# A change to a kernel

A Trainium2 kernel in Tile for eight cores. Each change is traced through the code before it is run; then its result is given, and at the end why.

## The inputs

From the reference program:

~~~python
D_MODEL = 2048
BATCH = 1
SEQ = 256
DEPTH = 1
N_MEM = 256
MLSTM_WIDTH = D_MODEL // 2
MLSTM_HEADS = 4
MLSTM_HEAD_DIM = MLSTM_WIDTH // MLSTM_HEADS
MLSTM_CHUNK = 64
CONV_WIDTH = 4
ATTN_WIDTH = D_MODEL - MLSTM_WIDTH
ATTN_HEAD_DIM = 128
ATTN_HEADS = ATTN_WIDTH // ATTN_HEAD_DIM
DILATED_PATTERNS = ((128, 1), (512, 4), (2048, 16))
ATTN_BLOCK = 128
REL_BUCKETS = 32
REL_MAX_DISTANCE = 2048
XATTN_HEADS = 4
XATTN_HEAD_DIM = D_MODEL // XATTN_HEADS
FFN_HIDDEN = -(-8 * D_MODEL // (3 * 256)) * 256
DEEPNORM_ALPHA = (2 * DEPTH) ** 0.25
DEEPNORM_BETA = (8 * DEPTH) ** -0.25
LN_EPS = 1e-5
IN_SPLITS = (MLSTM_WIDTH, MLSTM_WIDTH, MLSTM_WIDTH, MLSTM_WIDTH, MLSTM_HEADS, MLSTM_HEADS,
             ATTN_WIDTH, ATTN_WIDTH, ATTN_WIDTH)
IN_WIDTH = sum(IN_SPLITS)
kernel_name = "hymba_mlstm_dilated_attn_deepnorm"
_drawn_inputs = setup_float32
def setup_float32(seed: int = 0) -> dict:
    key = jax.random.key(0)
    ks = jax.random.split(key, 24)
    nrm = lambda k, shape, scale: jax.random.normal(k, shape, jnp.float32) * scale
    beta = DEEPNORM_BETA
    col_scales = (1.0, 1.0, beta, 1.0, 1.0, 1.0, 1.0, 1.0, beta)
    col_scale = jnp.concatenate([jnp.full((n,), s, jnp.float32) for n, s in zip(IN_SPLITS, col_scales)])
    x = nrm(ks[0], (BATCH, SEQ, D_MODEL), 1.0)
    mem = nrm(ks[1], (BATCH, N_MEM, D_MODEL), 1.0)
    w_in = nrm(ks[2], (DEPTH, D_MODEL, IN_WIDTH), D_MODEL ** -0.5) * col_scale
    forget_init = jnp.tile(jnp.linspace(3.0, 6.0, MLSTM_HEADS, dtype=jnp.float32)[None], (DEPTH, 1))
    gate_b = jnp.concatenate([nrm(ks[3], (DEPTH, MLSTM_HEADS), 0.1),
                              forget_init + nrm(ks[4], (DEPTH, MLSTM_HEADS), 0.1)], axis=-1)
    conv_w = nrm(ks[5], (DEPTH, CONV_WIDTH, 2 * MLSTM_WIDTH), CONV_WIDTH ** -0.5)
    conv_b = nrm(ks[6], (DEPTH, 2 * MLSTM_WIDTH), 0.02)
    mh_g = 1.0 + nrm(ks[7], (DEPTH, MLSTM_WIDTH), 0.02)
    rel_bias = nrm(ks[8], (REL_BUCKETS, ATTN_HEADS), 0.5)
    w_out = nrm(ks[9], (DEPTH, D_MODEL, D_MODEL), D_MODEL ** -0.5) * beta
    xq = nrm(ks[10], (DEPTH, D_MODEL, D_MODEL), D_MODEL ** -0.5)
    xk = nrm(ks[11], (DEPTH, D_MODEL, D_MODEL), D_MODEL ** -0.5)
    xv = nrm(ks[12], (DEPTH, D_MODEL, D_MODEL), D_MODEL ** -0.5) * beta
    xo = nrm(ks[13], (DEPTH, D_MODEL, D_MODEL), D_MODEL ** -0.5) * beta
    w1 = nrm(ks[14], (DEPTH, D_MODEL, FFN_HIDDEN), D_MODEL ** -0.5)
    w3 = nrm(ks[15], (DEPTH, D_MODEL, FFN_HIDDEN), D_MODEL ** -0.5)
    w2 = nrm(ks[16], (DEPTH, FFN_HIDDEN, D_MODEL), FFN_HIDDEN ** -0.5) * beta
    ln_g = 1.0 + nrm(ks[17], (DEPTH, 3, D_MODEL), 0.02)
    ln_b = nrm(ks[18], (DEPTH, 3, D_MODEL), 0.02)
    return {"x": x, "mem": mem, "w_in": w_in, "gate_b": gate_b, "conv_w": conv_w, "conv_b": conv_b,
            "mh_g": mh_g, "rel_bias": rel_bias, "w_out": w_out, "xq": xq, "xk": xk, "xv": xv,
            "xo": xo, "w1": w1, "w3": w3, "w2": w2, "ln_g": ln_g, "ln_b": ln_b}
def setup_float32(seed=0):
    import zlib
    import numpy as np
    out = dict(_drawn_inputs(seed))
    spreads = {}
    factors = {'conv_b': 8.0, 'mh_g': 8.0, 'rel_bias': 3.089}
    for name, (base, spread) in spreads.items():
        noise = np.random.default_rng([zlib.crc32(name.encode()), seed]).standard_normal(out[name].shape)
        drawn = base * np.exp(spread * noise) if base else spread * noise
        out[name] = __import__('jax').numpy.asarray(drawn.astype(out[name].dtype))
    for name, factor in factors.items():
        out[name] = (out[name] * factor).astype(out[name].dtype)
    return out
def setup_inputs():
    return {k: jnp.asarray(v).astype(jnp.bfloat16) for k, v in setup_float32(0).items()}
~~~

## The kernel

This version passes the check below. Parts that the changes do not touch are left out, as marked.

~~~python
import math
import numpy as np
import ml_dtypes
from concourse import bass, mybir
from concourse.libnrt import PhysicalAddress, get_dma_mask_from_physical, logical_to_physical_core_id
BF = mybir.dt.bfloat16
F32 = mybir.dt.float32
ALU = mybir.AluOpType
ACT = mybir.ActivationFunctionType
AX = mybir.AxisListType
ALPHA = 2.0 ** 0.25
EPS = 1e-5
GROUPS = [list(range(8))]
ALL8 = ("core_a", "core_b", "hbm")
def input_shard_spec():
    return {
        "rel_bias": (None, ALL8),
        "w_out": (None, None, ALL8),
        "xk": (None, None, ALL8),
        "xv": (None, None, ALL8),
        "xo": (None, None, ALL8),
        "w1": (None, None, ALL8),
        "w3": (None, None, ALL8),
        "w2": (None, ALL8, None),
    }
def _buckets():
    d = np.arange(256)
    f = np.maximum(d, 1).astype(np.float32)
    lb = 16 + (np.log(f / np.float32(16)) / np.float32(math.log(128.0)) * np.float32(16)).astype(np.int32)
    return np.where(d < 16, d, np.minimum(lb, 31))
def _tables():
# ... lines 32 to 47 left out
    anti = ident[::-1].copy()
    hi = maskln.astype(ml_dtypes.bfloat16)
    lo = (maskln - hi.astype(np.float32)).astype(ml_dtypes.bfloat16)
    bfc = np.concatenate([ident, anti, tri], axis=1).astype(ml_dtypes.bfloat16)
    return np.concatenate([hi, lo], axis=1), bfc, onehot.astype(ml_dtypes.bfloat16)
def kernel(tc, ins, outs):
    nc = tc.nc
    out = outs[0]
    pid = nc.partition_id()
    hd = pid // 2
    jj = pid % 2
    mask_np, bfc_np, onehot_np = _tables()
    mask_d = nc.inline_tensor(mask_np, name="c_mask")
    bfc_d = nc.inline_tensor(bfc_np, name="c_bf")
    onehot_d = nc.inline_tensor(onehot_np, name="c_onehot")
    wrow_d = nc.dram_tensor("wrow_scratch", [1, 384], BF)
    from contextlib import ExitStack
    with ExitStack() as es:
        sb = es.enter_context(tc.sbuf_pool(name="sb", bufs=1))
        big = es.enter_context(tc.sbuf_pool(name="big", bufs=1))
        wk = es.enter_context(tc.sbuf_pool(name="wk", bufs=2))
        pacc = es.enter_context(tc.psum_pool(name="pacc", bufs=3))
        ptp = es.enter_context(tc.psum_pool(name="ptp", bufs=2))
        pst = es.enter_context(tc.psum_pool(name="pst", bufs=2))
        pkv = es.enter_context(tc.psum_pool(name="pkv", bufs=1))
        def kvs(shape, dt=F32):
            return pkv.tile(shape, dt, name="kv", tag="kv")
        def acc(shape, dt=F32):
            return pacc.tile(shape, dt, name="acc", tag="acc")
        def tps(shape, dt=BF):
            return ptp.tile(shape, dt, name="tp", tag="tp")
        def sps(shape, dt=F32):
            return pst.tile(shape, dt, name="st", tag="st")
        kP = sb.tile([128, 2, 2, 256], BF, name="kP")
        vP = sb.tile([128, 2, 2, 256], BF, name="vP")
        bufP = [sb.tile([128, 2048], BF, name=f"bufP{H}") for H in range(2)]
        bufQ = [sb.tile([128, 2048], BF, name=f"bufQ{H}") for H in range(2)]
        bufF = sb.tile([128, 4096], BF, name="bufF")
        stB = [sb.tile([8, 256], F32, name=f"stB{H}") for H in range(2)]
        rG = sb.tile([128, 4], F32, name="rG")
        yAll = [b[:].rearrange("p (r f) -> p r f", r=8) for b in bufQ]
        x1All = [b[:].rearrange("p (r k t) -> p r k t", r=8, k=2) for b in bufP]
        x2All = x1All
        oAll = [b[:].rearrange("p (r d t) -> p r d t", r=8, d=4) for b in bufQ]
        a2a = [b[:].rearrange("p (r f) -> p r f", r=8) for b in bufQ]
        fin = [bufF[:, H * 2048:(H + 1) * 2048].rearrange("p (r f) -> p r f", r=8) for H in range(2)]
        rM = bufF[:, 0:2316]
        shared = [t[:] for t in (kP, vP, bufF, rG, *bufP, *bufQ, *stB)]
        names = ["m0", "m1", "m2", "m3", "m4", "k", "v"]
        names += [f"{n}{H}" for n in ("y", "s0", "x1", "o", "s1", "x2", "a", "f") for H in range(2)]
        cc = es.enter_context(tc.collective(replica_groups=GROUPS, shared_outs=shared, sems=len(names)))
        sem_of = dict(zip(names, cc.sems))
        def gather(key, dst, src, pattern):
            inc = cc.remote_dma_broadcast_einops(dst, src, remote_sem=sem_of[key], repeat=pattern)
            cc.wait_inc(sem_of[key], inc, acquire=[dst])
        def pair_send(key, moves, acquire, to_self=False):
            sem = sem_of[key]
            incs = set()
            for arm in tc.SwitchCoreId([mybir.EngineType.Pool], n=128):
                rank = arm.logical % 8
                inc = 0
                for to in (rank ^ 1, rank) if to_self else (rank ^ 1,):
                    phys = logical_to_physical_core_id(arm.logical - rank + to, arm.node_id_4)
                    pa = PhysicalAddress.from_phys(phys, node_id=arm.node_id_4)
                    mask = get_dma_mask_from_physical(int(arm) % 128, phys)
                    for dst, src in moves(rank % 2):
                        cc.remote_dma(dst, src, remote_sem=sem, pid=pa.pnc, routing_id=pa.rid, dma_engine_mask=mask)
                        inc += bin(mask).count("1")
                incs.add(inc)
            (inc,) = incs
            cc.wait_inc(sem, inc, acquire=acquire)
        x_d = ins["x"][0]
        mem_d = ins["mem"][0]
        wi = ins["w_in"][0]
        bfc = sb.tile([128, 640], BF, name="bfc")
        nc.scalar.dma_start(out=bfc[:], in_=bfc_d[:, :])
        onehot = sb.tile([32, 384], BF, name="onehot")
        nc.scalar.dma_start(out=onehot[:], in_=onehot_d[:, :])
        relb = sb.tile([32, 1], BF, name="relb")
        nc.scalar.dma_start(out=relb[:], in_=ins["rel_bias"][:, :])
        gb = sb.tile([1, 8], BF, name="gb")
        nc.scalar.dma_start(out=gb[:], in_=ins["gate_b"][:, :])
        ident = bfc[:, 0:128]
        anti = bfc[:, 128:256]
        trib = bfc[:, 384:512]
        xr = big.tile([128, 2, 1024], BF, name="xr", offset=28800)
        for H in range(2):
            nc.sync.dma_start(out=xr[:, H, :], in_=x_d[H * 128:(H + 1) * 128, bass.ds(jj * 1024, 1024)])
        flight = []
        depth = [4]
        def load(out, in_):
            inst = nc.sync.dma_start(out=out, in_=in_)
            inst = getattr(inst, "ins", inst)
            if len(flight) >= depth[0]:
                tc.add_manual_dep(
                    inst, flight[-depth[0]].name, mybir.DependencyInfo(mybir.DependencyClass.Sync, mybir.DependencyReason.DATA), reason="paced loads"
                )
            flight.append(inst)
        def wload(name, src, cols, n, **kw):
            chunks = src.shape[0] // 128
            t = big.tile([128, chunks, cols], BF, name=name, **kw)
            v = src.rearrange("(c p) f -> p c f", p=128)
            for i in range(n):
                sl = slice(i * chunks // n, (i + 1) * chunks // n)
                load(t[:, sl, :], v[:, sl, :])
            return t
        def half(name, col, cols, n, **kw):
            return wload(name, wi[bass.ds(jj * 1024, 1024), col if isinstance(col, slice) else bass.ds(col, cols)], cols, n, **kw)
        wkm = half("wkm", hd * 256 + 1024, 256, 2, offset=0)
        wg = half("wg", slice(4096, 4104), 8, 1, offset=28672)
        wqm = half("wqm", hd * 256, 256, 2, offset=4096)
        rows = sb.tile([15, 256], BF, name="rows")
# ... lines 160 to 167 left out
        mask = sb.tile([128, 2, 256], BF, name="mask")
# ... lines 169 to 174 left out
        xo_r = sb.tile([128, 2, 256], BF, name="xo_r")
        nc.sync.dma_start(out=xo_r[:], in_=x_d[:, bass.ds(pid * 256, 256)].rearrange("(b p) f -> p b f", p=128))
        rows2 = sb.tile([96, 128], BF, name="rows2")
        for i, n in enumerate(("ln_g", "ln_b")):
            nc.sync.dma_start(out=rows2[i * 48:(i + 1) * 48, :], in_=ins[n][0].rearrange("l (c p) -> (l c) p", p=128))
        memr = big.tile([128, 2, 2048], BF, name="memr", offset=41216)
        memv = mem_d.rearrange("(b p) f -> p b f", p=128)
# ... lines 182 to 189 left out
        warm = sb.tile([128, 512], BF, name="warm")
        nc.vector.memset(warm[:], 0.0)
        ones_bf = sb.tile([128, 128], BF, name="ones_bf")
        nc.vector.memset(ones_bf[:], 1.0)
        ones_w = sb.tile([128, 256], BF, name="ones_w")
        nc.vector.memset(ones_w[:], 1.0)
        half_bf = sb.tile([1, 128], BF, name="half_bf")
        nc.vector.memset(half_bf[:], 0.5)
        inv_bf = sb.tile([128, 128], BF, name="inv_bf")
        nc.vector.memset(inv_bf[:], 1.0 / 2048.0)
        ones_f = sb.tile([128, 128], F32, name="ones_f")
        nc.vector.memset(ones_f[:], 1.0)
        inv_f = sb.tile([8, 128], F32, name="inv_f")
        nc.vector.memset(inv_f[:], 1.0 / 2048.0)
        Tf = sb.tile([128, 512], F32, name="Tf")
        nc.vector.tensor_copy(Tf[:, 0:384], bfc[:, 256:640])
        nc.vector.tensor_copy(Tf[:, 384:512], ident)
        T = Tf[:, 0:384]
        identf = Tf[:, 384:512]
        I32 = mybir.dt.int32
        def rstd(pool, dst, var):
            shp = list(var.shape)
            t = pool.tile(shp, F32, name="rs_t")
            nc.vector.tensor_scalar(dst.bitcast(I32), var.bitcast(I32), -0.5, float(0x5F3759DF), op0=ALU.mult, op1=ALU.add)
            for _ in range(2):
                nc.vector.tensor_tensor(t[:], dst, dst, op=ALU.mult)
                nc.vector.scalar_tensor_tensor(t[:], t[:], -0.5, var, op0=ALU.mult, op1=ALU.mult)
                nc.vector.scalar_tensor_tensor(dst, t[:], 1.5, dst, op0=ALU.add, op1=ALU.mult)
        def one_by(func, name, after):
            t = sb.tile([128, 1], F32, name=name)
            nc.scalar.activation(t[:], after, func, scale=0.0, bias=0.0 if func == ACT.Exp else 1.0)
            return t
        def spin(n):
            sp_ = acc([128, 512])
            for i in range(n):
                nc.tensor.matmul(sp_[:], warm[:, 0:128], warm[:], start=(i == 0), stop=(i == n - 1))
# ... lines 226 to 233 left out
        xT = big.tile([128, 8, 2, 132], BF, name="xT", offset=32896)
        nc.vector.memset(xT[:, :, 0, 0:4], 0.0)
        for H in range(2):
# ... lines 237 to 242 left out
        xW = big.tile([128, 2, 8, 2, 64], BF, name="xW", offset=37120)
# ... lines 244 to 246 left out
        sM = mx_.tile([128, 2316], BF, name="sM")
        own = mx_.tile([128, 1292], BF, name="own")
        LK, LQ, LA, LV, LVM, LO, LEND = 0, 512, 780, 1292, 1548, 2060, 2316
        OQ, OA, OV, OO = 0, 268, 780, 1036
        ps = acc([128, 2, 2, 128])
        for d in range(2):
            for c in range(8):
                nc.tensor.matmul(ps[:, d], wkm[:, c, d * 128:(d + 1) * 128], xT[:, c, :, 4:132], start=(c == 0), stop=(c == 7))
        nc.scalar.copy(sM[:, LK:LQ], ps[:].rearrange("p d a b -> p (d a b)"))
        def q_win(s):
            ps = acc([128, 2, 2, 67])
            for d in range(2):
                for c in range(8):
                    nc.tensor.matmul(
                        ps[:, d], wqm[:, c, d * 128:(d + 1) * 128], xT[:, c, :, bass.ds(place[s] * 64 + 1, 67)],
                        start=(c == 0), stop=(c == 7),
                    )
            dst = sM[:, LQ:LA] if s else own[:, OQ:OA]
            nc.scalar.copy(dst, ps[:].rearrange("p d a b -> p (d a b)"))
        q_win(1)
        gps = sps([128, 2, 2])
        gbv = gb[:].rearrange("p (a b) -> p a b", a=2)[:, :, bass.ds(hd, 1)]
        for b in range(2):
            for c in range(8):
                rhs = wg[:, c, :].rearrange("p (a b) -> p a b", a=2)[:, :, bass.ds(hd, 1)]
                nc.tensor.matmul(gps[:, b, :], xT[:, c, b, 4:132], rhs, start=(c == 0), stop=False)
            nc.tensor.matmul(gps[:, b, :], half_bf[:], gbv, start=False, stop=True)
        sG = mx_.tile([128, 4], F32, name="sG")
        nc.vector.tensor_copy(sG[:], gps[:].rearrange("p a b -> p (a b)"))
        wr_ps = sps([1, 384])
        nc.tensor.matmul(wr_ps[:], relb[:], onehot[:], start=True, stop=True)
        wr = sb.tile([1, 384], BF, name="wr")
        nc.vector.tensor_copy(wr[:], wr_ps[:])
        nc.gpsimd.dma_start(out=wrow_d[:, :], in_=wr[:])
        btr = sb.tile([128, 256], BF, name="btr")
        toep = bass.AP(tensor=wrow_d, offset=0, ap=[[1, 128], [1, 256]])
        nc.gpsimd.dma_start(out=btr[:], in_=toep)
        pair_send("m0", lambda j: [(rG[:], sG[:]), (rM[:, LK:LQ], sM[:, LK:LQ])], [rM[:, LK:LQ], rG[:]])
        cols = sb.tile([128, 2, 15], F32, name="cols")
        tp = tps([128, 2, 16])
# ... lines 287 to 289 left out
        dg = mx_.tile([128, 2, 2, 5, 128], BF, name="dg")
# ... lines 291 to 294 left out
        mhg = mx_.tile([128, 2], F32, name="mhg")
        nc.vector.tensor_scalar(mhg[:], cols[:, :, 10], 0.5, None, op0=ALU.mult)
        Town = mx_.tile([128, 2, 2, 64], F32, name="Town")
        for b in range(2):
            tv = T[:, 128 - 128 * b:384 - 128 * b].rearrange("p (a b) -> p a b", a=2)
            nc.vector.tensor_copy(Town[:, b], tv[:, :, bass.ds(jj * 64, 64)])
        q_win(0)
        pair_send("m1", lambda j: [(rM[:, LQ:LA], sM[:, LQ:LA])], [rM[:, LQ:LA]])
        for s in (1, 0):
            ps = acc([128, 2, 2, 128])
            for i, w in enumerate((wqa, wka)):
                for c in range(8):
                    nc.tensor.matmul(
                        ps[:, i], w[:, c, bass.ds(place[s] * 128, 128)], xT[:, c, :, 4:132], start=(c == 0), stop=(c == 7)
                    )
            dst = (sM[:, LA:LV] if s else own[:, OA:OV]).rearrange("p (i t) -> p i t", i=2)
            src = ps[:].rearrange("p i a b -> p i (a b)")
            nc.scalar.activation(dst[:, 0], src[:, 0], ACT.Copy, scale=128.0 ** -0.5)
            nc.scalar.copy(dst[:, 1], src[:, 1])
        for s in (1, 0):
            ps = acc([128, 2, 128])
            for b in range(2):
                for c in range(8):
                    nc.tensor.matmul(
                        ps[:, b], xT[:, c, b, 4:132], wva[:, c, bass.ds(place[s] * 128, 128)], start=(c == 0), stop=(c == 7)
                    )
            dst = sM[:, LV:LVM] if s else own[:, OV:OO]
            nc.scalar.copy(dst, ps[:].rearrange("p a b -> p (a b)"))
        pair_send("m2", lambda j: [(rM[:, LA:LVM], sM[:, LA:LVM])], [rM[:, LA:LVM]])
        ysend = mx_.tile([128, 2, 256], BF, name="ysend")
        kmT = mx_.tile([128, 2, 256], BF, name="kmT")
        qmT = mx_.tile([128, 2, 2, 64], BF, name="qmT")
        uk = acc([128, 2, 256])
        for d in range(2):
            nc.tensor.matmul(uk[:, d], dg[:, 1, d, 4], ones_w[:], start=True, stop=False)
            for h, part in enumerate((sM, rM)):
                for t in range(4):
                    lo = LK + d * 256
                    nc.tensor.matmul(
                        uk[:, d, t:256], dg[:, 1, d, 3 - t], part[:, lo:lo + 256 - t], start=False, stop=(h == 1 and t == 3)
                    )
        th = mx_.tile([128, 2, 256], BF, name="th_k")
        nc.scalar.activation(th[:], uk[:], ACT.Tanh, scale=0.5)
        nc.vector.scalar_tensor_tensor(kmT[:], th[:], 1.0, uk[:], op0=ALU.add, op1=ALU.mult)
        ps = acc([128, 2, 256])
        for b in range(2):
            for c in range(8):
                nc.tensor.matmul(ps[:, b], xT[:, c, b, 4:132], wvm[:, c, :], start=(c == 0), stop=(c == 7))
        nc.scalar.copy(sM[:, LVM:LO], ps[:].rearrange("p a b -> p (a b)"))
        pair_send("m3", lambda j: [(rM[:, LVM:LO], sM[:, LVM:LO])], [rM[:, LVM:LO]])
        g = mx_.tile([128, 2, 2], F32, name="g")
        nc.vector.tensor_tensor(g[:].rearrange("p a b -> p (a b)"), sG[:], rG[:], op=ALU.add)
        ab = mx_.tile([128, 2], F32, name="ab")
        nc.scalar.activation(ab[:], g[:, :, 1], ACT.Abs)
        nc.scalar.activation(ab[:], ab[:], ACT.Exp, scale=-1.0)
        nc.scalar.activation(ab[:], ab[:], ACT.Ln, bias=1.0)
        nlf = mx_.tile([128, 2], F32, name="nlf")
        nc.vector.tensor_scalar(nlf[:], g[:, :, 1], -1.0, 0.0, op0=ALU.mult, op1=ALU.max)
        nc.vector.tensor_tensor(nlf[:], nlf[:], ab[:], op=ALU.add)
        wide = lambda col: col.broadcast_to([128, 128])
        cps = sps([128, 256])
        nc.tensor.matmul(cps[:], wide(nlf[:, 0:1]), T[:, 128:384], start=True, stop=False)
        nc.tensor.matmul(cps[:, 128:256], wide(nlf[:, 1:2]), T[:, 128:256], start=False, stop=False)
        nc.tensor.matmul(cps[:, 0:128], wide(g[:, 0, 0:1]), identf, start=False, stop=False)
        nc.tensor.matmul(cps[:, 128:256], wide(g[:, 1, 0:1]), identf, start=False, stop=True)
        def o_win(s):
            ps = acc([128, 256])
            for c in range(8):
                nc.tensor.matmul(ps[:], xW[:, s, c].rearrange("p a b -> p (a b)"), wom[:, c, :], start=(c == 0), stop=(c == 7))
            nc.scalar.copy(sM[:, LO:LEND] if s else own[:, OO:OO + 256], ps[:])
        o_win(1)
        pair_send("m4", lambda j: [(rM[:, LO:LEND], sM[:, LO:LEND])], [rM[:, LO:LEND]])
        Mb = mx_.tile([128, 256], F32, name="Mb")
        nc.vector.tensor_tensor_scan(Mb[:], cps[:], warm[:, 0:256], 0.0, op0=ALU.max, op1=ALU.max)
        negM = mx_.tile([128, 2, 64], F32, name="negM")
        nc.vector.tensor_scalar(
            negM[:], Mb[:].rearrange("p (a b) -> p a b", a=2)[:, :, bass.ds(jj * 64, 64)], -1.0, None, op0=ALU.mult
        )
        nmf = negM[:].rearrange("p a b -> p (a b)")
        aps = sps([128, 4])
        nc.tensor.matmul(aps[:, 0:1], T[:, 128:256], nlf[:, 0:1], start=True, stop=True)
        nc.tensor.matmul(aps[:, 1:2], T[:, 256:384], nlf[:, 0:1], start=True, stop=False)
        nc.tensor.matmul(aps[:, 1:2], T[:, 128:256], nlf[:, 1:2], start=False, stop=True)
        for b in range(2):
            nc.tensor.matmul(aps[:, 2:3], Town[:, b].rearrange("p a b -> p (a b)"), nlf[:, b:b + 1], start=(b == 0), stop=False)
        nc.tensor.matmul(aps[:, 2:3], nmf[0:1, :], ones_f[0:1, 0:1], start=False, stop=True)
        acol = mx_.tile([128, 2], F32, name="acol")
        nc.vector.tensor_tensor(acol[:], aps[:, 0:2], g[:, :, 0], op=ALU.add)
        em = mx_.tile([128, 1], F32, name="em")
        nc.scalar.activation(em[:], aps[:, 2:3], ACT.Exp)
        D = mx_.tile([128, 192], F32, name="D")
        nc.vector.tensor_scalar(D[:, 0:128], nmf, acol[:, 0:1], 0.0, op0=ALU.add, op1=ALU.min)
        nc.vector.tensor_scalar(D[:, 128:192], nmf[:, 64:128], acol[:, 1:2], 0.0, op0=ALU.add, op1=ALU.min)
        nc.scalar.activation(D[:], D[:], ACT.Exp)
        msk = trib[:, bass.ds(jj * 64, 64)]
        nc.vector.tensor_tensor(D[:, 0:64], D[:, 0:64], msk, op=ALU.mult)
        nc.vector.tensor_tensor(D[:, 128:192], D[:, 128:192], msk, op=ALU.mult)
        o_win(0)
        xres = sb.tile([128, 2, 2, 128], BF, name="xres")
        tp = tps([128, 2, 2, 128])
        for k in range(2):
            for H in range(2):
                nc.tensor.transpose(tp[:, k, H, :], xo_r[:, H, k * 128:(k + 1) * 128], ident)
        nc.vector.tensor_copy(xres[:], tp[:])
        cols2 = sb.tile([128, 2, 3, 16], F32, name="cols2")
        gb1 = sb.tile([128, 2, 16], BF, name="gb1")
        tp = tps([128, 96])
        nc.tensor.transpose(tp[:], rows2[:], ident[0:96, 0:96])
        nc.vector.tensor_copy(cols2[:].rearrange("p i l c -> p (i l c)"), tp[:])
        nc.vector.tensor_copy(gb1[:], cols2[:, :, 0, :])
        gbT = sb.tile([8, 2, 256], BF, name="gbT")
        for i, n in enumerate(("ln_g", "ln_b")):
            nc.gpsimd.dma_start(out=gbT[:, i, :], in_=ins[n][0, 2, :].rearrange("(k f) -> k f", k=8))
        sel = sb.tile([8, 128], BF, name="sel")
        nc.vector.tensor_copy(sel[:].rearrange("q (t k) -> q t k", t=16), ident[0:8, 0:8].unsqueeze(1).broadcast_to([8, 16, 8]))
        agx = sb.tile([128, 2, 2, 128], F32, name="agx")
        for k in range(2):
            nc.vector.tensor_scalar(agx[:, k], xres[:, k], cols[:, k, 11:12], ALPHA, op0=ALU.mult, op1=ALU.mult)
        uq = acc([128, 2, 2, 64])
        win = lambda t_, lo, d: t_[:, lo + d * 134:lo + d * 134 + 134].rearrange("p (a b) -> p a b", a=2)
        for d in range(2):
            nc.tensor.matmul(uq[:, d], dg[:, 0, d, 4], ones_w[:, 0:128], start=True, stop=False)
            for h, part in enumerate((win(own, OQ, d), win(rM, LQ, d))):
                for t in range(4):
                    nc.tensor.matmul(uq[:, d], dg[:, 0, d, 3 - t], part[:, :, 3 - t:67 - t], start=False, stop=(h == 1 and t == 3))
        thq = mx_.tile([128, 2, 2, 64], BF, name="th_q")
        nc.scalar.activation(thq[:], uq[:], ACT.Tanh, scale=0.5)
        nc.vector.scalar_tensor_tensor(qmT[:], thq[:], 1.0, uq[:], op0=ALU.add, op1=ALU.mult)
        qkT = mx_.tile([128, 2, 256], BF, name="qkT")
        nc.vector.tensor_tensor(qkT[:].rearrange("p a b -> p (a b)"), own[:, OA:OV], rM[:, LA:LV], op=ALU.add)
        qaT, kaT = qkT[:, 0], qkT[:, 1]
        probs = []
        for H in range(2):
            n = 128 * (H + 1)
            off = 256 - n
            s = acc([128, 256])
            nc.tensor.matmul(s[:, 0:n], ident, mask[:, 0, off:256], start=True, stop=False)
            nc.tensor.matmul(s[:, 0:n], ident, mask[:, 1, off:256], start=False, stop=False)
            nc.tensor.matmul(s[:, 0:n], anti, btr[:, off:256], start=False, stop=False)
            nc.tensor.matmul(s[:, 0:n], qaT[:, H * 128:(H + 1) * 128], kaT[:, 0:n], start=False, stop=True)
            mx = mw.tile([128, 1], F32, name="att_mx")
            nc.vector.tensor_reduce(mx[:], s[:, 0:n], axis=AX.X, op=ALU.max, negate=True)
            pr = mw.tile([128, 256], BF, name="att_p")
            sm = mw.tile([128, 1], F32, name="att_sm")
            nc.scalar.activation(pr[:, 0:n], s[:, 0:n], ACT.Exp, bias=mx[:], accum_out=sm[:])
            rc = mw.tile([128, 1], F32, name="att_rc")
            nc.vector.reciprocal(rc[:], sm[:])
# ... lines 442 to 444 left out
        sw = mx_.tile([128, 2, 128], BF, name="sw")
# ... lines 446 to 453 left out
        memT = big.tile([128, 16, 256], BF, name="memT", offset=49408)
        def mem_t(b, gq):
            tp = tps([128, 8, 128]) if gq else kvs([128, 8, 128], BF)
            for i in range(8):
                c = gq * 8 + i
                nc.tensor.transpose(tp[:, i, :], memr[:, b, c * 128:(c + 1) * 128], ident)
            dst = memT[:, gq * 8:gq * 8 + 8, b * 128:(b + 1) * 128]
            nc.vector.tensor_copy(dst[:, 0:4], tp[:, 0:4])
            nc.scalar.copy(dst[:, 4:8], tp[:, 4:8])
        ksend = sb.tile([128, 2, 256], BF, name="ksend")
        kps = []
        def k_proj(d):
            if d == 0:
                kps.append(kvs([128, 2, 256]))
            ps = kps[0][:, d]
            for c in range(16):
                nc.tensor.matmul(ps[:], wxk[:, c, d * 128:(d + 1) * 128], memT[:, c, :], start=(c == 0), stop=(c == 15))
            if d == 1:
                nc.scalar.copy(ksend[:], kps[0][:])
        vsend = sb.tile([128, 2, 256], BF, name="vsend")
        vps = []
        def v_proj(b, lo, hi):
            if b == 0 and lo == 0:
                vps.append(kvs([128, 2, 256]))
            ps = vps[0][:, b]
            for c in range(lo, hi):
                nc.tensor.matmul(ps, memT[:, c, b * 128:(b + 1) * 128], wxv[:, c, :], start=(c == 0), stop=(c == 15))
            if hi == 16:
                nc.scalar.copy(vsend[:, b, :], ps)
        pts = []
        def attn_t(H):
            pr = probs[H]
            tp = tps([128, 2, 128])
            for b in range(H + 1):
                nc.tensor.transpose(tp[:, b, :], pr[:, b * 128:(b + 1) * 128], ident)
            pT = mw.tile([128, 2, 128], BF, name="att_pT")
            nc.vector.tensor_copy(pT[:, 0:H + 1, :], tp[:, 0:H + 1, :])
            pts.append(pT)
        def attn_mm(H):
            pT = pts[H]
            yps = acc([128, 128])
            for b in range(H + 1):
                for h, (part, lo) in enumerate(((own, OV), (rM, LV))):
                    nc.tensor.matmul(
                        yps[:], part[:, lo + b * 128:lo + b * 128 + 128], pT[:, b, :], start=(b == 0 and h == 0), stop=(b == H and h == 1)
                    )
            nc.scalar.copy(ysend[:, H, 0:128], yps[:])
        mem_t(0, 0)
        ops_ = acc([128, 256])
        nc.tensor.matmul(ops_[:], ident, own[:, OO:OO + 256], start=True, stop=False)
        nc.tensor.matmul(ops_[:], ident, rM[:, LO:LEND], start=False, stop=True)
        tho = mx_.tile([128, 256], BF, name="tho")
        nc.scalar.activation(tho[:], ops_[:], ACT.Tanh, scale=0.5)
# ... lines 507 to 511 left out
        for b in range(2):
            for h, part in enumerate((sM, rM)):
                lo = LVM + b * 256
                nc.tensor.matmul(nps[:, 0:256], sw[:, b, :], part[:, lo:lo + 256], start=(b == 0 and h == 0), stop=(b == 1 and h == 1))
        dn = mx_.tile([128, 4], F32, name="dn")
        nc.vector.scalar_tensor_tensor(dn[:, 0:1], nps[:, 256:257], -1.0, em[:], op0=ALU.mult, op1=ALU.max)
        nc.vector.tensor_tensor(dn[:, 0:1], dn[:, 0:1], nps[:, 256:257], op=ALU.max)
        nc.vector.scalar_tensor_tensor(dn[:, 1:2], dn[:, 0:1], EPS, dn[:, 0:1], op0=ALU.mult, op1=ALU.mult)
        bst = mx_.tile([128, 6], F32, name="bst")
        nc.vector.bn_stats(bst[:], nps[:, 0:256])
        mv = mx_.tile([128, 2], F32, name="mv")
# ... lines 523 to 526 left out
        ym = mx_.tile([128, 256], BF, name="ym")
        nc.vector.scalar_tensor_tensor(ym[:], nps[:, 0:256], mv[:, 0:1], tho[:], op0=ALU.subtract, op1=ALU.mult)
        one_x = one_by(ACT.Exp, "one_x", dn[:, 3:4])
        dsc = mx_.tile([128, 128], BF, name="dsc")
# ... lines 531 to 539 left out
        for e in range(2):
            nc.tensor.matmul(tp[:, e, :, :].rearrange("p a b -> p (a b)"), ym[:, e * 128:(e + 1) * 128], dsc[:], start=True, stop=True)
        for e in range(2):
            nc.vector.tensor_scalar(ysend[:, :, 128 + e * 64:192 + e * 64], tp[:, e, :, :], mhg[:, e:e + 1], None, op0=ALU.mult)
        for H in range(2):
            gather(f"y{H}", yAll[H], ysend[:, H, :], "R p f -> S p R f")
        mxs.close()
        lt = es.enter_context(tc.sbuf_pool(name="lt", bufs=2, reuse_waits="tile"))
        k_proj(0)
        depth[0] = 3
        w1 = wload("w1t", ins["w1"][0], 704, 16, offset=0)
        w3 = wload("w3t", ins["w3"][0], 704, 16, offset=22528)
        one = [{}, {}]
        def stats_of(H, resid, ps):
            xp = wk.tile([128, 2, 2, 128], BF, name="xp")
            nc.vector.scalar_tensor_tensor(xp[:, 0], resid, ALPHA, ps[:], op0=ALU.mult, op1=ALU.add)
            nc.scalar.activation(xp[:, 1], xp[:, 0], ACT.Square)
            one[H]["xp"] = xp
        def send_stats(l, H):
            xp = one[H]["xp"]
            sp_ = sps([1, 2, 128])
            for k in range(2):
                nc.tensor.matmul(sp_[:], ones_bf[:, 0:1], xp[:, :, k, :], start=(k == 0), stop=(k == 1))
            st = wk.tile([1, 256], F32, name="st_send")
            nc.scalar.copy(st[:], sp_[:].rearrange("p a b -> p (a b)"))
            gather(f"s{l}{H}", stB[H][:], st[:], "R p f -> S (R p) f")
        def send_x(H):
            gather(f"x1{H}", x1All[H], one[H]["xg"][:], "R p a f -> S p R a f")
        def w_out(H, between=None):
            ps = acc([128, 2, 128])
            y = yAll[H]
            for k in range(2):
                i = 0
                for r in range(8):
                    nc.tensor.matmul(ps[:, k, :], wout[:, 8 + r, k * 128:(k + 1) * 128], y[:, r, 0:128], start=(i == 0), stop=False)
                    i += 1
                for h in range(4):
                    for e in range(2):
                        nc.tensor.matmul(
                            ps[:, k, :], wout[:, h * 2 + e, k * 128:(k + 1) * 128],
                            y[:, 2 * h:2 * h + 2, 128 + e * 64:192 + e * 64], start=False, stop=(i == 15),
                        )
                        i += 1
                if between and k == 0:
                    between()
            xg = wk.tile([128, 2, 128], BF, name="xg")
            for k in range(2):
                nc.vector.scalar_tensor_tensor(xg[:, k], ps[:, k], cols[:, k, 11:12], agx[:, k, H], op0=ALU.mult, op1=ALU.add)
            one[H]["xg"] = xg
            if H == 0:
                send_x(0)
            stats_of(H, xres[:, :, H, :], ps)
        def row_stats(H):
            mine = lt.tile([8, 2, 2, 64], F32, name="st_own")
            cst = sps([128, 2, 2])
            sv = stB[H][:].rearrange("p (i t) -> p i t", i=2)[:, :, bass.ds(jj * 64, 64)]
            nc.vector.tensor_copy(mine[:], sv.unsqueeze(2).broadcast_to([8, 2, 2, 64]))
            for i in range(2):
                nc.tensor.matmul(cst[:, i, 0:1], stB[H][:, i * 128:i * 128 + 128], inv_f[:, 0:1], start=True, stop=True)
            for i in range(2):
                nc.tensor.matmul(cst[:, i, 1:2], mine[:, i].rearrange("p a b -> p (a b)"), inv_f[:, 0:1], start=True, stop=True)
            cs = lt.tile([128, 5, 2], F32, name="cs")
            m, w, hw, r, nsd = (cs[:, q] for q in range(5))
            nc.vector.tensor_copy(cs[:, 0:2], cst[:])
            nc.vector.tensor_tensor(nsd, m, m, op=ALU.mult)
            nc.vector.tensor_tensor(w, nsd, w, op=ALU.subtract)
            nc.vector.tensor_scalar(w, w, 0.0, EPS, op0=ALU.min, op1=ALU.subtract)
            nc.vector.tensor_scalar(r.bitcast(I32), w.bitcast(I32), -0.5, float(0x1F3759DF), op0=ALU.mult, op1=ALU.add)
            nc.vector.tensor_scalar(hw, w, 0.5, None, op0=ALU.mult)
            for _ in range(2):
                nc.vector.tensor_tensor(nsd, r, r, op=ALU.mult)
                nc.vector.tensor_tensor(nsd, nsd, hw, op=ALU.mult)
                nc.vector.scalar_tensor_tensor(r, nsd, 1.5, r, op0=ALU.add, op1=ALU.mult)
            nc.vector.tensor_tensor(nsd, w, r, op=ALU.mult)
            one[H]["cs"] = cs
        def bias(H):
            cs = one[H]["cs"]
            bs = lt.tile([64, 256], F32, name="x_b")
            nc.vector.tensor_scalar(bs[:], gk[0:64, 0, :], cs[0:64, 0, 1:2], None, op0=ALU.mult)
            nc.vector.scalar_tensor_tensor(bs[:], gk[0:64, 1, :], cs[0:64, 4, 1:2], bs[:], op0=ALU.mult, op1=ALU.add)
            one[H]["bs"] = bs
        def q_proj(H, ds_):
            x1 = x1All[H]
            if 0 in ds_:
                one[H]["qp"] = acc([128, 4, 64])
            qp = one[H]["qp"]
            for d in ds_:
                for c in range(16):
                    nc.tensor.matmul(
                        qp[:, d, :], wxq[:, c, d * 128:(d + 1) * 128], x1[:, c // 2, c % 2, bass.ds(jj * 64, 64)],
                        start=(c == 0), stop=(c == 15),
                    )
            if 3 in ds_:
                qT = lt.tile([128, 4, 64], BF, name="xqT")
                nc.scalar.activation(qT[:], qp[:], ACT.Copy, scale=512.0 ** -0.5)
                one[H]["qT"] = qT
        def scores(H):
            qT, cs = one[H]["qT"], one[H]["cs"]
            sp_ = acc([64, 256])
            for d in range(4):
                nc.tensor.matmul(sp_[:], qT[:, d, :], kP[:, d // 2, d % 2, :], start=(d == 0), stop=(d == 3))
            s_ = lt.tile([64, 256], F32, name="x_s")
            nc.vector.tensor_tensor(s_[:], sp_[:], one[H]["bs"][:], op=ALU.subtract)
            mx = lt.tile([64, 1], F32, name="x_mx")
            nc.vector.tensor_reduce(mx[:], s_[:], axis=AX.X, op=ALU.max, negate=True)
            nc.vector.tensor_tensor(mx[:], mx[:], cs[0:64, 3, 1:2], op=ALU.mult)
            pr = lt.tile([64, 256], BF, name="x_p")
            sm = lt.tile([64, 1], F32, name="x_sm")
            nc.scalar.activation(pr[:], s_[:], ACT.Exp, bias=mx[:], scale=cs[0:64, 3, 1:2], accum_out=sm[:])
            rc = lt.tile([64, 1], F32, name="x_rc")
            nc.vector.reciprocal(rc[:], sm[:])
            dr = lt.tile([64, 64], BF, name="x_dr")
            nc.vector.tensor_scalar(dr[:], ident[0:64, 0:64], rc[:], one_x[0:64, :], op0=ALU.mult, op1=ALU.mult)
            one[H]["pr"], one[H]["dr"] = pr, dr
        def attend(H):
            pr = one[H]["pr"]
            tp = tps([128, 2, 64], F32)
            for b in range(2):
                nc.tensor.matmul(tp[:, b, :], pr[:, b * 128:(b + 1) * 128], one[H]["dr"][:], start=True, stop=True)
            pT = lt.tile([128, 2, 64], BF, name="x_pT")
            nc.vector.tensor_copy(pT[:], tp[:])
            one[H]["pT"] = pT
        def attend_v(H):
            pT = one[H]["pT"]
            op_ = acc([128, 4, 64])
            for d in range(4):
                for b in range(2):
                    nc.tensor.matmul(
                        op_[:, d, :], vP[:, d // 2, b, (d % 2) * 128:(d % 2) * 128 + 128],
                        pT[:, b, :], start=(b == 0), stop=(b == 1),
                    )
            os_ = lt.tile([128, 4, 64], BF, name="osend")
            nc.scalar.copy(os_[:], op_[:])
            one[H]["osend"] = os_
            gather(f"o{H}", oAll[H], os_[:], "R p a f -> S p R a f")
        def local_norm(H):
            cs, xp = one[H]["cs"], one[H]["xp"]
            dd = lt.tile([128, 2, 128], F32, name="dd")
            nc.vector.tensor_scalar(dd[:, 0], identf, cs[:, 3, 0:1], None, op0=ALU.mult)
            nc.vector.tensor_scalar(dd[:, 1], dd[:, 0], cs[:, 0, 0:1], None, op0=ALU.mult)
            mp = tps([128, 2, 128], F32)
            nc.tensor.matmul(mp[:], ones_f[:], dd[:], start=True, stop=True)
            t = lt.tile([128, 2, 128], F32, name="xn1")
            nc.vector.tensor_tensor(t[:], xp[:, 0], mp[:, 0:1, :].broadcast_to([128, 2, 128]), op=ALU.mult)
            nc.vector.tensor_tensor(t[:], t[:], mp[:, 1:2, :].broadcast_to([128, 2, 128]), op=ALU.subtract)
            xs = sb.tile([128, 2, 128], BF, name=f"xs0{H}")
            for k in range(2):
                nc.scalar.activation(xs[:, k, :], t[:, k, :], ACT.Identity, scale=cols[:, k, 11:12], bias=cols[:, k, 13:14])
            one[H]["xs"] = xs
        def x_o(H):
            o = oAll[H]
            ps = acc([128, 2, 128])
            for k in range(2):
                i = 0
                for h in range(4):
                    for d in range(4):
                        nc.tensor.matmul(
                            ps[:, k, :], wxo[:, h * 4 + d, k * 128:(k + 1) * 128], o[:, 2 * h:2 * h + 2, d, :],
                            start=(i == 0), stop=(i == 15),
                        )
                        i += 1
            stats_of(H, one[H]["xs"][:], ps)
        def norm_apply(H):
            xp = one[H]["xp"]
            mp = kvs([128, 2, 128])
            nc.tensor.matmul(mp[:], inv_f[:], stB[H][:], start=True, stop=True)
            var = wk.tile([128, 128], F32, name="var")
            nc.scalar.activation(var[:], mp[:, 0, :], ACT.Square)
            t = wk.tile([128, 2, 128], F32, name="xn")
            nc.vector.tensor_tensor(t[:], xp[:, 0], mp[:, 0:1, :].broadcast_to([128, 2, 128]), op=ALU.subtract)
            nc.vector.tensor_tensor(var[:], mp[:, 1, :], var[:], op=ALU.subtract)
            nc.vector.tensor_scalar(var[:], var[:], 0.0, EPS, op0=ALU.max, op1=ALU.add)
            nc.vector.reciprocal(var[:], var[:])
            rs = wk.tile([128, 128], F32, name="rs")
            nc.scalar.activation(rs[:], var[:], ACT.Sqrt)
            xs = sb.tile([128, 2, 128], BF, name=f"xs1{H}")
            for k in range(2):
                nc.vector.tensor_tensor(t[:, k], t[:, k], rs[:], op=ALU.mult)
                if k == 0:
                    nc.scalar.activation(xs[:, k, :], t[:, k, :], ACT.Identity, scale=cols[:, k, 12:13], bias=cols[:, k, 14:15])
                else:
                    nc.vector.tensor_scalar(xs[:, k, :], t[:, k, :], cols[:, k, 12:13], cols[:, k, 14:15], op0=ALU.mult, op1=ALU.add)
            one[H]["xs1"] = xs
            gather(f"x2{H}", x2All[H], xs[:], "R p a f -> S p R a f")
        def stage_ffn(H, between=None):
            x2 = x2All[H]
            hT = lt.tile([128, 6, 128], BF, name="hT")
            for t0 in (0, 2, 4):
                ps = acc([128, 2, 2, 128])
                for t in (t0, t0 + 1):
                    if between:
                        between(t)
                    lo = min(t * 128, 576)
                    for wi_, w in ((0, w1), (1, w3)):
                        for c in range(16):
                            nc.tensor.matmul(
                                ps[:, wi_, t - t0, :], w[:, c, lo:lo + 128], x2[:, c // 2, c % 2, :],
                                start=(c == 0), stop=(c == 15),
                            )
                th = lt.tile([128, 2, 128], BF, name="f_th")
                nc.scalar.activation(th[:], ps[:, 0], ACT.Tanh, scale=0.5)
                gg = lt.tile([128, 2, 128], F32, name="f_g")
# ... lines 742 to 746 left out
            part = lt.tile([128, 8, 16, 16], BF, name="part")
            for q in range(4):
                ps = acc([128, 4, 128])
                for t in range(4):
                    for kc in range(6):
# ... lines 752 to 754 left out
                        )
                dst = part[:, :, q * 4:(q + 1) * 4, :].rearrange("p s c t -> p c s t")
                src = ps[:].rearrange("p c (s t) -> p c s t", s=8)
                nc.vector.tensor_copy(dst[:, 0:2], src[:, 0:2])
                nc.scalar.copy(dst[:, 2:4], src[:, 2:4])
            s = sem_of[f"a{H}"]
            inc = cc.remote_dma_broadcast_einops(
# ... lines 762 to 764 left out
        def stage_out(H):
            ps = kvs([128, 256])
            for r in range(8):
                nc.tensor.matmul(ps[:], ident, a2a[H][:, r, :], start=(r == 0), stop=(r == 7))
            z = lt.tile([128, 2, 16, 16], BF, name="z")
            x2v = x2All[H].rearrange("p r k t -> p (r k) t")[:, :, bass.ds(pid * 16, 16)]
            psv = ps[:].rearrange("p (c t) -> p c t", c=16)
            sp_ = sps([128, 2, 16])
            for h in range(2):
                cs_ = slice(h * 8, (h + 1) * 8)
                nc.vector.scalar_tensor_tensor(z[:, 0, cs_], x2v[:, cs_], ALPHA, psv[:, cs_], op0=ALU.mult, op1=ALU.add)
                nc.scalar.activation(z[:, 1, cs_], z[:, 0, cs_], ACT.Square)
                for c in range(h * 8, (h + 1) * 8):
                    nc.tensor.matmul(sp_[:], inv_bf[:], z[:, :, c, :], start=(c == 0), stop=(c == 15))
            zg = lt.tile([128, 16, 16], F32, name="z_t")
            nc.vector.tensor_tensor(zg[:], z[:, 0], cols2[:, 0, 2, :].unsqueeze(2).broadcast_to([128, 16, 16]), op=ALU.mult)
            ms = lt.tile([128, 2, 16], F32, name="z_ms")
            nc.vector.tensor_copy(ms[:], sp_[:])
            var = lt.tile([128, 16], F32, name="z_var")
            nc.vector.tensor_tensor(var[:], ms[:, 0, :], ms[:, 0, :], op=ALU.mult)
            nc.vector.tensor_tensor(var[:], ms[:, 1, :], var[:], op=ALU.subtract)
            nc.vector.tensor_scalar(var[:], var[:], 0.0, EPS, op0=ALU.max, op1=ALU.add)
            rs = lt.tile([128, 16], F32, name="z_rs")
            nc.vector.reciprocal(var[:], var[:])
            nc.scalar.activation(rs[:], var[:], ACT.Sqrt)
            zo_ = lt.tile([128, 2, 16, 8], BF, name="z_o")
            nc.vector.tensor_tensor(
                zo_[:].rearrange("p i t k -> p k i t"),
                zg[:].rearrange("p (k i) t -> p k i t", i=2),
                rs[:].unsqueeze(1).unsqueeze(1).broadcast_to([128, 8, 2, 16]), op=ALU.mult
            )
            mrs = lt.tile([8, 16], F32, name="z_mrs")
            nc.vector.scalar_tensor_tensor(mrs[:], ms[0:8, 0, :], -1.0, rs[0:8, :], op0=ALU.mult, op1=ALU.mult)
            smr = lt.tile([8, 16, 8], BF, name="z_smr")
            nc.vector.tensor_tensor(
                smr[:], sel[:].rearrange("q (t k) -> q t k", t=16), mrs[:].unsqueeze(2).broadcast_to([8, 16, 8]), op=ALU.mult
            )
            tp = tps([128, 2, 128], F32)
            for i in range(2):
                nc.tensor.matmul(tp[:, i, :], zo_[:, i].rearrange("p t k -> p (t k)"), ident, start=True, stop=False)
                nc.tensor.matmul(tp[:, i, :], sel[:], gbT[:, 1, i * 128:(i + 1) * 128], start=False, stop=False)
                nc.tensor.matmul(
                    tp[:, i, :], smr[:].rearrange("q t k -> q (t k)"), gbT[:, 0, i * 128:(i + 1) * 128], start=False, stop=True
                )
            fs = lt.tile([128, 256], BF, name="fs")
            nc.scalar.copy(fs[:], tp[:].rearrange("p a b -> p (a b)"))
            gather(f"f{H}", fin[H], fs[:], "R p f -> S p R f")
            dst = out[0, H * 128:(H + 1) * 128, :].flatten().rearrange("(s p f) -> p s f", s=8, f=256)
            nc.sync.dma_start(out=dst, in_=fin[H])
        k_proj(1)
        pair_send("k", lambda j: [(kP[:, j], ksend[:])], [kP[:]], to_self=True)
        order.close()
        order.enter_context(tc.manual_schedule(engines={mybir.EngineType.PE, mybir.EngineType.DVE, mybir.EngineType.Activation}))
        w_out(0)
        gwp = tps([128, 4, 2], F32)
        for d in range(4):
            for c in range(16):
                nc.tensor.matmul(gwp[:, d], wxq[:, c, d * 128:(d + 1) * 128], gb1[:, :, c], start=(c == 0), stop=(c == 15))
        gwq = sb.tile([128, 4, 2], BF, name="gwq")
        nc.scalar.copy(gwq[:], gwp[:])
        spin(2)
        send_stats(0, 0)
        gkp = kvs([128, 2, 256])
        for i in range(2):
            for d in range(4):
                nc.tensor.matmul(
                    gkp[:, i], gwq[:, d, i:i + 1].broadcast_to([128, 128]), kP[:, d // 2, d % 2, :], start=(d == 0), stop=(d == 3)
                )
        gk = sb.tile([128, 2, 256], F32, name="gk")
        nc.scalar.activation(gk[:], gkp[:], ACT.Copy, scale=512.0 ** -0.5)
        v_proj(0, 0, 8)
        q_proj(0, (0, 1, 2, 3))
        row_stats(0)
        bias(0)
        v_proj(0, 8, 16)
        scores(0)
        v_proj(1, 0, 16)
        pair_send("v", lambda j: [(vP[:, j], vsend[:])], [vP[:]], to_self=True)
        w2 = big.tile([128, 6, 2048], BF, name="w2t", offset=45056)
        for i in range(5):
            for q in range(2):
                sl = slice(q * 1024, (q + 1) * 1024)
                load(w2[:, i, sl], ins["w2"][0][i * 128:(i + 1) * 128, sl])
        for q in range(2):
            load(w2[:, 5, q * 1024:(q + 1) * 1024], ins["w2"][0][576:704, q * 1024:(q + 1) * 1024])
        w_out(1)
        attend(0)
        spin(4)
        attend_v(0)
        send_x(1)
        local_norm(0)
        send_stats(0, 1)
        q_proj(1, (0, 1))
        x_o(0)
        q_proj(1, (2, 3))
        send_stats(1, 0)
        row_stats(1)
        norm_apply(0)
        one_f = [one_by(ACT.Exp, "one_f", one[0]["xs1"][:, 0, 0:1])]
        bias(1)
        scores(1)
        spin(20)
        def hook(t):
            if t == 1:
                attend(1)
            elif t == 2:
                attend_v(1)
            elif t == 3:
                local_norm(1)
            elif t == 4:
                x_o(1)
            elif t == 5:
                send_stats(1, 1)
            elif t == 6:
                norm_apply(1)
                order.close()
                one_f[0] = one_by(ACT.Exp, "one_f2", one[1]["xs1"][:, 0, 0:1])
        stage_ffn(0, hook)
        stage_out(0)
        stage_ffn(1)
        stage_out(1)
~~~

## The check

Each version is built for the chip and then run in the instruction-level simulator with its race detector on. The run must end, and the outputs must be finite and agree with the reference within bounds. A version can fail by a data race, a semaphore race, a deadlock, NaN or inf, wrong values, a read of memory that it has not written, or a refusal by the build. The simulator fills memory that was never written with NaN and refuses most reads of bytes that still belong to an earlier tile. Tile gives a tile its slot at its first write; tiles of one tag take their slots in the order in which the code first writes them, while other ready work may be reordered; a deadlock over slots is found when the kernel is built.

## Change 1, to the kernel above

~~~diff
--- before.py
+++ after.py
@@ -93,7 +93,7 @@
         fin = [bufF[:, H * 2048:(H + 1) * 2048].rearrange("p (r f) -> p r f", r=8) for H in range(2)]
         rM = bufF[:, 0:2316]
         shared = [t[:] for t in (kP, vP, bufF, rG, *bufP, *bufQ, *stB)]
-        names = ["m0", "m1", "m2", "m3", "m4", "k", "v"]
+        names = ["m0", "m1", "m2", "m3", "g1", "k", "v"]
         names += [f"{n}{H}" for n in ("y", "s0", "x1", "o", "s1", "x2", "a", "f") for H in range(2)]
         cc = es.enter_context(tc.collective(replica_groups=GROUPS, shared_outs=shared, sems=len(names)))
         sem_of = dict(zip(names, cc.sems))
@@ -341,7 +341,6 @@
             for c in range(8):
                 nc.tensor.matmul(ps[:, b], xT[:, c, b, 4:132], wvm[:, c, :], start=(c == 0), stop=(c == 7))
         nc.scalar.copy(sM[:, LVM:LO], ps[:].rearrange("p a b -> p (a b)"))
-        pair_send("m3", lambda j: [(rM[:, LVM:LO], sM[:, LVM:LO])], [rM[:, LVM:LO]])
         g = mx_.tile([128, 2, 2], F32, name="g")
         nc.vector.tensor_tensor(g[:].rearrange("p a b -> p (a b)"), sG[:], rG[:], op=ALU.add)
         ab = mx_.tile([128, 2], F32, name="ab")
@@ -363,7 +362,7 @@
                 nc.tensor.matmul(ps[:], xW[:, s, c].rearrange("p a b -> p (a b)"), wom[:, c, :], start=(c == 0), stop=(c == 7))
             nc.scalar.copy(sM[:, LO:LEND] if s else own[:, OO:OO + 256], ps[:])
         o_win(1)
-        pair_send("m4", lambda j: [(rM[:, LO:LEND], sM[:, LO:LEND])], [rM[:, LO:LEND]])
+        pair_send("m3", lambda j: [(rM[:, LVM:LEND], sM[:, LVM:LEND])], [rM[:, LVM:LEND]])
         Mb = mx_.tile([128, 256], F32, name="Mb")
         nc.vector.tensor_tensor_scan(Mb[:], cps[:], warm[:, 0:256], 0.0, op0=ALU.max, op1=ALU.max)
         negM = mx_.tile([128, 2, 64], F32, name="negM")
@@ -808,11 +807,10 @@
                 )
             fs = lt.tile([128, 256], BF, name="fs")
             nc.scalar.copy(fs[:], tp[:].rearrange("p a b -> p (a b)"))
-            gather(f"f{H}", fin[H], fs[:], "R p f -> S p R f")
             dst = out[0, H * 128:(H + 1) * 128, :].flatten().rearrange("(s p f) -> p s f", s=8, f=256)
-            nc.sync.dma_start(out=dst, in_=fin[H])
-        k_proj(1)
-        pair_send("k", lambda j: [(kP[:, j], ksend[:])], [kP[:]], to_self=True)
+            for key, lo, hi in ((f"f{H}", 0, 64), (f"g{H}", 64, 128)) if H else ((f"f{H}", 0, 128),):
+                gather(key, fin[H][lo:hi], fs[lo:hi, :], "R p f -> S p R f")
+                nc.sync.dma_start(out=dst[lo:hi], in_=fin[H][lo:hi])
         order.close()
         order.enter_context(tc.manual_schedule(engines={mybir.EngineType.PE, mybir.EngineType.DVE, mybir.EngineType.Activation}))
         w_out(0)
@@ -851,17 +849,18 @@
         attend(0)
         spin(4)
         attend_v(0)
+        send_stats(0, 1)
         send_x(1)
         local_norm(0)
-        send_stats(0, 1)
+        spin(6)
+        x_o(0)
+        row_stats(1)
         q_proj(1, (0, 1))
-        x_o(0)
+        send_stats(1, 0)
+        bias(1)
         q_proj(1, (2, 3))
-        send_stats(1, 0)
-        row_stats(1)
         norm_apply(0)
         one_f = [one_by(ACT.Exp, "one_f", one[0]["xs1"][:, 0, 0:1])]
-        bias(1)
         scores(1)
         spin(20)
         def hook(t):
~~~

### Trace

1. The diff, hunk by hunk.
 - Names: `"m4"` becomes `"g1"`. The first list still has 7 names and the second adds 8 × 2 = 16, so `sems=len(names)` stays 23.
 - The `m3` block: the send after the `wvm` projection is removed.
 - The `m4` block: replaced by one send on `m3` of `rM[:, LVM:LEND]`, after `o_win(1)`.
 - `stage_out`: for `H=1` the final gather and store are split into partitions 0:64 on `f1` and 64:128 on `g1`. For `H=0` one part remains.
 - The same hunk deletes `k_proj(1)` and `pair_send("k", ...)`, which stood just after `stage_out`. These touch `kps[0]`, `ksend`, `kP` and semaphore `k`.
 - Schedule: `send_stats(0, 1)` moves ahead of `send_x(1)`; `x_o(0)`, `row_stats(1)`, `send_stats(1, 0)` and `bias(1)` move; a `spin(6)` is added.

2. Does every name still have a key that exists? `m4` has no remaining printed use. `g1` is used only as `f"g{H}"` with `H=1`; for `H=0` the tuple is `((f"f{H}", 0, 128),)`, so `g0` is never looked up. `sem_of` contains `g1`. The local tile named `g` is a separate Python variable. Closed.

3. Merged send. Constants: `LVM=1548`, `LO=2060`, `LEND=2316`. The source is columns 1548 to 2315 of `sM`, of width 2316.
 - Columns 1548:2060 come from `nc.scalar.copy(sM[:, LVM:LO], ...)`, and 2060:2316 from `o_win(1)` with `s=1`. Both precede the send in the code.
 - The acquire covers `rM[:, LVM:LEND]`, exactly the destination.
 - The readers are `rM[:, LO:LEND]` in the `ops_` matmul and `part[:, lo:lo+256]` with `lo = 1548` or `1804`. Both come after the send, and both ranges lie inside the acquired one.
 - `m3` has one `pair_send`, hence one increment total and one wait. The old `m3` wait left together with its own send. Closed.

4. Split of the last gather. For `H=1` the first trip has `lo,hi = 0,64`: the source is `fs[0:64, :]`, the destination `fin[1][0:64]`, the semaphore `f1`, and `dst[0:64]` is stored. The second has 64,128 on `g1`.
 - `dst` is rearranged to `p s f`, with p = 32768·2/(8·256)... corrected: 128 rows × 2048 = 262144 elements, and 262144/(8·256) = 128, so `p` is 128 and the two slices cover it.
 - Each store reads only the half that its own wait acquires. Two semaphores serve two gathers, so neither wait can be met by the other's increments.
 - `fin[1]` is columns 2048:4096 of `bufF`, overlapping `rM` at 2048:2316. Those `rM` columns are read in the mLSTM part, and a peer sends `f1` only after its `a1` exchange, which needs every core far past that part. Closed.

5. The deleted K block. Old lines: `k_proj(1)` and `pair_send("k", lambda j: [(kP[:, j], ksend[:])], [kP[:]], to_self=True)`. Is either reissued elsewhere in the diff?
 - The third hunk header is `-808,11 +807,10`: four lines out and three in, all visible. The fourth hunk is `-851,17 +849,18`; its added lines hold no `k_proj` and no `"k"`. The span between them is unchanged: the offset is -1 before the third hunk and -2 after it, which fits 851 against 849.
 - So the only remaining printed call is `k_proj(0)`, before the `w1` load. It opens `kps[0]` with `kvs([128, 2, 256])` and accumulates `kps[0][:, 0]` over c = 0..15.
 - `nc.scalar.copy(ksend[:], kps[0][:])` sits under `if d == 1`, so it never executes. `ksend` is never written.

6. Who then writes `kP`? It is created by `kP = sb.tile([128, 2, 2, 256], BF, name="kP")`, with no memset printed. It is listed in `shared`, which gives peers an address but copies no data.
 - Its destination use was solely the `k` send, which wrote `kP[:, 0]` and `kP[:, 1]` from the two cores of the pair, with `[kP[:]]` acquired. `vP` has its own send, into `vP[:, j]`, and does not touch `kP`.
 - No core sends on semaphore `k` any more, and none waits on it; send and wait sat in the same `pair_send`. No wait is left stranded, so this does not hang.

7. Who reads `kP`? First, after `w_out(0)`: `gwq[:, d, i:i + 1].broadcast_to([128, 128]), kP[:, d // 2, d % 2, :]`. For i=0, d=0 this is the moving operand `kP[:, 0, 0, :]`, 128 partitions × 256 bf16. The middle trip d=2 reads `kP[:, 1, 0, :]`; the last, i=1, d=3, reads `kP[:, 1, 1, :]`. All four blocks are unwritten.
 - `scores(0)` and `scores(1)` read the same blocks again as `kP[:, d // 2, d % 2, :]`.
 - The check fills unwritten memory with NaN and names a read of such memory as a failure. If it were let through, `gkp` would be NaN, then `gk`, `bs`, `s_`, `pr`, and so the outputs.
 - Finding: an unwritten read on every core and on every schedule, at the first `gkp` matmul.

8. Does the half-used `kv` slot block something earlier? `pkv` has `bufs=1`. `kps[0]` is written by `k_proj(0)` and has no later accessor; its release depends on its accessors, all issued. The next `kv` tile, `gkp`, can take the slot. No cycle.

9. The moved schedule.
 - `xp` has two slots: `w_out(0)`, `w_out(1)`, then `x_o(0)` as third. The third needs the readers of the first done: `send_stats(0, 0)` and `local_norm(0)`. Both precede `x_o(0)`, and `spin(6)` between them touches only an `acc` tile.
 - `stB[1]`: `send_stats(0, 1)` gathers into it and `row_stats(1)` reads it after. A peer overwrites it only through `send_stats(1, 1)` after `x_o(1)`, which needs `o1` from every core, and each `o1` follows that core's `scores(1)`, which uses `cs` from `row_stats(1)`.
 - `stB[0]` is likewise overwritten by `s10` after `x_o(0)`, which needs `o0` from all cores and thus their `row_stats(0)`.
 - `bias(1)` follows `row_stats(1)` and precedes `scores(1)`. It reads `gk`, already spoiled by step 7.
 - `acc` order after `attend_v(0)`: the spin tile, the `x_o(0)` tile, then `qp` for `H=1`. There are three slots, and each earlier tile is finished by instructions ahead of it. Closed.

10. Left-out lines: parts of `stage_ffn` and a few others are not printed. The printed call was the only `pair_send` on `k`, and the verdict rests on its removal.

11. Ranking. The certain fault is step 7: `kP` has no writer, and the `gkp` matmul reads it. NaN in the outputs is its consequence if the read itself were not refused. The remaining edits close. The forecast is a failure by a read of never-written memory, with NaN the next most likely label.

Verdict before the run: it reads memory that it has not written, or goes out of bounds (chance of passing: 2 in 100).

### Result

The version read memory that it had not written, or went out of bounds.

~~~text
concourse.bass_interp.WorkerFailure: Worker process crashed during simulation: 1 (exit code 1), 3 (exit code 1), 4 (exit code 1), 5 (exit code 1), 6 (exit code 1), 7 (exit code 1), 8 (exit code 1)
Worker 1 raised RuntimeError: Attempt to read data for sbuf tensor kP_122 (id: 6) accessed memory that's uninitialized
(The other workers' errors are in this exception's `raised`, and on stderr.)
~~~

## Trying a fix

Steps 5 to 7 found this fault. The message's `kP_122` is the tile `kP`, whose only writer was the deleted `pair_send("k", ...)`. A repair must restore that send together with `k_proj(1)`, which fills `ksend`, at their old place ahead of `order.close()`.

~~~diff
--- before.py
+++ after.py
@@ -812,4 +812,6 @@
                 gather(key, fin[H][lo:hi], fs[lo:hi, :], "R p f -> S p R f")
                 nc.sync.dma_start(out=dst[lo:hi], in_=fin[H][lo:hi])
+        k_proj(1)
+        pair_send("k", lambda j: [(kP[:, j], ksend[:])], [kP[:]], to_self=True)
         order.close()
         order.enter_context(tc.manual_schedule(engines={mybir.EngineType.PE, mybir.EngineType.DVE, mybir.EngineType.Activation}))
~~~

`k_proj(1)` completes `kps[0]`, its copy fills `ksend`, and each core sends to itself and its partner, so both halves of `kP` land before the acquired reads in `gkp` and `scores`. The `kv` slot passes to `gkp` as in the passing kernel. The remaining risk is a fault that the crash hid: the split last gather on `f1` and `g1`, or the reordered schedule. Both trace clean over the printed lines, so a pass is likely. Chance of passing: 89 in 100.

The patched version passed the check.

The run confirms that `kP` now has its writer, and the patch cures the fault; the patched version was not run on a chip. It gives up only the deletion of the `k` block. The merged `m3` send, the split last gather and the new schedule passed together. "must restore" the calls "at their old place" is too strong: by the code, a place just before `w_out(0)`, ahead of the `gkp` matmul, would also give `kP` its writer before its first read; that was not run.

## Why change 1 failed

The deciding rule, that a version can fail by a read of memory that it has not written, comes from the check. Before the change, `acquire=[kP[:]]` in the `k` send held the later reads of `kP` until the announced count had arrived; deleting the call removed the data and that wait together.

A chip would be harmed as well: by the code, the keys never reach `kP`, so the scores would be formed from whatever bytes lay there. Not run on a chip.

The trace in hindsight. Steps 5 to 7 decided it. Step 5 miscounts the hunks: `-808,11 +807,10` is the fourth and `-851,17 +849,18` the fifth; its line counts and offsets are right, so its finding is unchanged.

Step 4's reason, "a peer sends `f1` only after its `a1` exchange", holds: `f1` carries data that `stage_out(1)` computes from `a2a[1]`. The rest of `rM`, columns 0:2048, lies under `fin[0]`, whose gather `f0` the change leaves in one part.

Step 8 leaned on release behaviour of the builder rather than a printed line, and its case of a half-used `kv` tile is gone once `k_proj(1)` is back. The patched version keeps the merged `m3` send of step 3, the split gather of step 4 and the moved schedule of step 9, and it passed, which agrees with the closings there.

To carry over. When a diff moves or deletes a block that ends in a remote send, look for the new place of that call and list who else writes its destination before the first read.
